# A change to a kernel

A Trainium2 kernel in raw Bass. Each change is traced through the code before it is run; then its result is given, and at the end why.

## The inputs

From the reference program:

~~~python
D_MODEL = 1024
BATCH = 1
SEQ = 256
DEPTH = 1
DEC_BATCH = 1
DEC_SEQ = 512
PAST_LEN = 128
EPS = 1e-6
NEG_INF = -1e30
N_Q_HEADS = 16
N_KV_HEADS = 4
Q_PER_KV = N_Q_HEADS // N_KV_HEADS
HEAD_DIM = 64
ATTN_WIDTH = N_Q_HEADS * HEAD_DIM
KV_WIDTH = N_KV_HEADS * HEAD_DIM
WINDOW = 128
ATTN_BLOCK = 128
ROPE_THETA = 10000.0
D_INNER = 2 * D_MODEL
SSM_HEAD_DIM = 64
N_SSM_HEADS = D_INNER // SSM_HEAD_DIM
N_SSM_GROUPS = 4
HEADS_PER_GROUP = N_SSM_HEADS // N_SSM_GROUPS
D_STATE = 128
BC_WIDTH = N_SSM_GROUPS * D_STATE
CONV_DIM = D_INNER + 2 * BC_WIDTH
CONV_W = 7
CHUNK = 128
N_EXPERT_GROUPS = 4
EXPERTS_PER_GROUP = 8
N_EXPERTS = N_EXPERT_GROUPS * EXPERTS_PER_GROUP
TOP_K = 2
D_EXPERT = 512
ROW_BLOCK = 128
PROJ_SIZES = (ATTN_WIDTH, KV_WIDTH, KV_WIDTH, D_INNER, CONV_DIM, N_SSM_HEADS, N_SSM_HEADS, D_MODEL, D_MODEL)
D_PROJ = sum(PROJ_SIZES)
kernel_name = 'hybrid_swa_ssd_hmoe_encoder'
~~~

The reference program's inputs, by name, type and shape:

~~~text
x_prompt: float32 [1, 256, 1024]
x_sample: float32 [1, 512, 1024]
norm_mix: float32 [1, 1024]
w_in: float32 [1, 1024, 8768]
q_norm: float32 [1, 64]
k_norm: float32 [1, 64]
attn_sink: float32 [1, 16]
conv_w: float32 [1, 7, 3072]
conv_b: float32 [1, 3072]
a_log_fwd: float32 [1, 32]
a_log_bwd: float32 [1, 32]
dt_bias_fwd: float32 [1, 32]
dt_bias_bwd: float32 [1, 32]
d_skip: float32 [1, 32]
ssm_norm: float32 [1, 2048]
w_out_attn: float32 [1, 1024, 1024]
w_out_ssm: float32 [1, 2048, 1024]
w_o: float32 [1, 1024, 1024]
norm_ffn: float32 [1, 1024]
w_router_group: float32 [1, 1024, 4]
b_router_group: float32 [1, 4]
w_router_expert: float32 [1, 1024, 32]
b_router_expert: float32 [1, 32]
w_gate: float32 [1, 32, 1024, 512]
w_up: float32 [1, 32, 1024, 512]
w_down: float32 [1, 32, 512, 1024]
~~~

## The kernel

This version passes the check below. Parts that the changes do not touch are left out, as marked.

~~~python
from contextlib import ExitStack, nullcontext
import concourse.bass as bass
import numpy as np
from concourse import mybir
F32 = mybir.dt.float32
I32 = mybir.dt.int32
F32R = mybir.dt.float32r
ALU = mybir.AluOpType
ACT = mybir.ActivationFunctionType
AX = mybir.AxisListType
P = 128
SEQS = (256, 512)
TOK = sum(SEQS)
NT = TOK // P
FIRST = (0, SEQS[0] // P)
TILES = tuple(n // P for n in SEQS)
D = 1024
KD = D // P
EPS = 1e-6
HQ, HKV, HD = 16, 4, 64
# ... lines 21 to 40 left out
NG, NE_G, NEXP = 4, 8, 32
DE = 512
KE = DE // P
CAP = 96
# ... lines 45 to 48 left out
BIG = 1e30
# ... lines 50 to 65 left out
C_R4 = 5 * P
C_R8 = C_R4 + NG
C_EC = C_R8 + NE_G
C_BLK = C_EC + NEXP
NBI = 16
C_NH = C_BLK + NBI
C_SLOT = C_NH + 1
C_TOK = C_SLOT + CAP
# ... lines 74 to 83 left out
R_DTB, R_ALOG, R_SKIP, R_SINK = 0, 64, 128, 160
R_BR = 176
R_FFN = R_BR + NG + NEXP
R_N = R_FFN + D
# ... lines 88 to 114 left out
def open_stage(core):
    nc, own = core.nc, ExitStack()
    def sb(name, shape, dt=F32):
        return own.enter_context(nc.sbuf_tensor(name, shape, dt))
    def sem(name):
        return own.enter_context(nc.semaphore(name))
    return own, sb, sem
def passing_semaphores(core):
    core.passing = []
    def sem(name):
        core.passing.append(core.nc.alloc_semaphore(name))
        return core.passing[-1]
# ... lines 127 to 137 left out
    last, n = None, len(lhs)
# ... lines 139 to 154 left out
    return act.activation(out, out, ACT.Exp, scale=-0.5)
# ... lines 156 to 163 left out
def norm_and_transpose(core):
    nc = core.nc
    own, sb, _ = open_stage(core)
    sem = passing_semaphores(core)
    LOADS = ((0, 1), (1, 1), (2, 2), (4, 2))
    AHEAD = 3
    with own:
# ... lines 171 to 173 left out
        rstd = sb("norm_rstd", [P, NT])
# ... lines 175 to 261 left out
def step_sizes(core):
    nc = core.nc
    own, sb, _ = open_stage(core)
    core.passed = core.passing
    sem = passing_semaphores(core)
    H2 = 2 * SH
    with own:
# ... lines 269 to 279 left out
        low_ok, sums_done, exp_in_ok, exp_ok, sumT_ok, sumT_out = (
# ... lines 281 to 284 left out
        with nc.Block() as block:
# ... lines 286 to 294 left out
            def _(pe):
                pe.wait_ge(w_low_ok, 1)
                weights = [(w_pair.high[:, k, :], w_pair.low[:, k, :]) for k in range(KD)]
# ... lines 298 to 347 left out
            def _(dve):
# ... lines 349 to 353 left out
                bias = core.row[:, R_DTB:R_DTB + H2].unsqueeze(1).to_broadcast([P, NT, H2])
# ... lines 355 to 442 left out
def ssd_groups(core):
    nc = core.nc
    own, sb, _ = open_stage(core)
    core.passed = core.passing
    sem = passing_semaphores(core)
# ... lines 448 to 459 left out
    with own:
# ... lines 461 to 478 left out
        tr_mm, tr_left, cb_mm, cb_ok = sem("ssd_tr_mm"), sem("ssd_tr_left"), sem("ssd_cb_mm"), sem("ssd_cb_ok")
        xend_ok, st_mm, st_ok, sum_ok = sem("ssd_xend_ok"), sem("ssd_st_mm"), sem("ssd_st_ok"), sem("ssd_sum_ok")
        sums_in = [sem(f"ssd_sums_in{u}") for u in range(NDEC)]
        diff_ok, capped, exp_ok, decay_ok, y_mm, y_ok = (
# ... lines 483 to 506 left out
        with nc.Block() as block:
# ... lines 508 to 689 left out
            def _(pool):
# ... lines 691 to 704 left out
                def directions(g, t):
                    pool.wait_ge(decay_ok, NT * g + t + 1)
                    both = decays[t % NDEC]
# ... lines 708 to 837 left out
def attention(core):
    nc = core.nc
    own, sb, _ = open_stage(core)
    core.passed = core.passing
    sem = passing_semaphores(core)
    NQT, NKT, NV = HQ * HD // P, HKV * HD // P, HKV * HD // P
# ... lines 844 to 848 left out
    MW = 5
# ... lines 850 to 854 left out
    for t, _ in GROUPS:
# ... lines 856 to 867 left out
    with own:
# ... lines 869 to 873 left out
        VX, SQ, SPREAD, K_COS = HKV * TOK, (HKV + NV) * TOK, (HKV + NV) * TOK + 4 * PT, (HKV + NV) * TOK + 6 * PT
# ... lines 875 to 877 left out
        spread = [part.rearrange("p (t n c) -> p t n c", t=2, n=HKV) for part in (buffers[:, SPREAD:K_COS], *square)]
# ... lines 879 to 881 left out
        mean, rstd, part = (sb(f"att_{n}", [P, NT, HKV, MW]) for n in ("mean", "rstd", "part"))
# ... lines 883 to 887 left out
        late_in, gain_in, v_in = sem("att_late_in"), sem("att_gain_in"), sem("att_v_in")
# ... lines 889 to 908 left out
        with nc.Block() as block:
            @block.sync
            def _(sp):
                def rows(at, n):
# ... lines 913 to 916 left out
                def swapped_queries(u):
                    tiles = slice(u * NQT // 2, (u + 1) * NQT // 2)
# ... lines 919 to 923 left out
                for u in range(2):
                    tiles = slice(u * NQT // 2, (u + 1) * NQT // 2)
# ... lines 926 to 937 left out
            def _(pe):
# ... lines 939 to 997 left out
                def values(g):
# ... lines 999 to 1060 left out
            def _(act):
# ... lines 1062 to 1098 left out
                def normed(g):
                    t, kv = GROUPS[g]
                    act.wait_ge(den_ok, g + 1)
                    for c in range(QPK):
                        h = QPK * kv + c
                        p = score[g % NSLOT][:, c, 1:1 + window(t)[1] * P]
                        last = act.activation(p, p, ACT.Copy, scale=den[:, t, h:h + 1])
                    last.then_inc(act_norm_ok, 1)
# ... lines 1107 to 1178 left out
            def _(dve):
# ... lines 1180 to 1230 left out
                def normed(g):
                    t, kv = GROUPS[g]
                    h = QPK * kv
                    dve.wait_ge(p_ok, QPK * g + QPK)
                    if g < ACT_NORMS:
                        dve.reciprocal(den[:, t, h:h + QPK], den[:, t, h:h + QPK]).then_inc(den_ok, 1)
                        return
                    dve.reciprocal(den[:, t, h:h + QPK], den[:, t, h:h + QPK])
                    dve.drain()
                    for c in range(QPK):
                        p = score[g % NSLOT][:, c, 1:1 + window(t)[1] * P]
                        last = dve.tensor_scalar(p, p, den[:, t, h + c:h + c + 1], None, ALU.mult)
                    last.then_inc(norm_ok, 1)
# ... lines 1244 to 1282 left out
def outputs(core):
    nc = core.nc
    own, sb, sem = open_stage(core)
    core.passed = core.passing
# ... lines 1287 to 1289 left out
    TILES_AT = {m: (m,) for m in range(CUT)} | {CUT + m: (CUT + 2 * m, CUT + 2 * m + 1) for m in range(CUT // 2)}
    MEAN_AT = max(TILES_AT) + 1
    with own:
        yb = [sb(f"ssm_yb{u}", [P, NT, P]) for u in range(2)]
        zs = [sb(f"ssm_zs{u}", [P, TOK]) for u in range(NZS)]
        square, total, rstd = sb("ssm_square", [P, TOK]), sb("ssm_total", [P, TOK]), sb("ssm_rstd", [P, TOK])
# ... lines 1296 to 1301 left out
        core.wo = core.right("mix_wo", [P, KD, D], core.mixer)
# ... lines 1303 to 1308 left out
        tr_mm, silu_ok, gated, high_ok, sq_ok, summed, y_ok = (
# ... lines 1310 to 1317 left out
        with nullcontext(core.block) as block:
# ... lines 1319 to 1376 left out
            def _(pe):
                def transposes(ct):
# ... lines 1379 to 1385 left out
                    last.then_inc(tr_mm, 1)
                def project(m):
# ... lines 1388 to 1392 left out
                    tiles = TILES_AT.get(m, ())
# ... lines 1394 to 1422 left out
            def _(act):
# ... lines 1424 to 1441 left out
                for m in range(3 * OUT):
# ... lines 1443 to 1448 left out
                    if m == MEAN_AT:
                        act.wait_ge(mean_ok, 1)
                        first_root(act, rstd[:, :], square[:, :]).then_inc(rstd_ok, 1)
# ... lines 1452 to 1456 left out
            def _(pool):
# ... lines 1458 to 1460 left out
                for m in range(3 * OUT):
                    for ct in TILES_AT.get(m, ()):
                        pool.wait_ge(sq_ok, ct + 1)
                        pool.tensor_tensor(total[:, :], total[:, :], square[:, :], ALU.add).then_inc(summed, 1)
# ... lines 1465 to 1467 left out
            def _(dve):
                def gating(ct):
                    dve.wait_ge(tr_mm, ct + 1)
# ... lines 1471 to 1476 left out
                def low(ct):
                    pair, k = y_pair(ct)
                    dve.wait_ge(high_ok, ct + 1)
                    dve.scalar_tensor_tensor(pair.low[:, k, :], zs[ct % NZS][:, :],
                                             core.feat[:, P_GSSM + ct:P_GSSM + ct + 1],
                                             pair.high[:, k, :].bitcast(F32), ALU.mult, ALU.subtract).then_inc(y_ok, 1)
                def evict(m):
# ... lines 1484 to 1499 left out
                    else:
# ... lines 1501 to 1510 left out
                        dve.tensor_tensor(merged[:, c, :], merged[:, c, :], g[:, :], ALU.add).then_inc(gates_used, 1)
                for k in range(KD):
                    dve.wait_ge(attn_high_ok, k + 1)
                    dve.tensor_tensor(attn.low[:, k, :], merged[:, k, :], attn.high[:, k, :].bitcast(F32),
                                      ALU.subtract).then_inc(attn_ok, 1)
                for m in range(3 * OUT):
# ... lines 1517 to 1527 left out
                    if m == MEAN_AT:
                        dve.wait_ge(mean_mm, 1)
                        for s in range(2):
                            last = dve.tensor_scalar(square[:, by_sequence(s)], core.bank[4 + s][:, 0:SEQS[s]], EPS,
                                                     None, ALU.add)
# ... lines 1533 to 1535 left out
def mix_and_route(core):
    nc = core.nc
    own, sb, sem = open_stage(core)
    NL = NG + NEXP
# ... lines 1540 to 1546 stand in the diff
        h2T = [sb(f"mix_h2T{u}", [P, KD, P]) for u in range(2)]
        logit = sb("r_logit", [P, NT, NL])
        g_exp, g_pick, cand4 = sb("r_g_exp", [P, NT, NG]), sb("r_g_pick", [P, NT, NG]), sb("r_cand4", [P, NT, NG])
        g_top, g_best, g_w = sb("r_g_top", [P, NT]), sb("r_g_best", [P, NT]), sb("r_g_w", [P, NT])
        spread = sb("r_spread", [P, NT, NG, NE_G])
        e_logit, cand8 = sb("r_e_logit", [P, NT, NE_G]), sb("r_cand8", [P, NT, NE_G])
        e_top, e_best = sb("r_e_top", [P, 2, NT]), sb("r_e_best", [P, NT])
        e_pick = sb("r_e_pick", [P, 2, NT, NE_G])
        ratio = sb("r_ratio", [P, NT])
        takes = core.takes
        both, before = sb("r_both", [P, NT, NEXP]), sb("r_before", [P, NT + 1, NEXP])
        ranks = sb("r_ranks", [P, 2, NT * NEXP])
        w_o_flat = wo[:, :, :].rearrange("p k n -> p (k n)")
        at_slot = w_o_flat[:, 0:2 * NT * CAP].rearrange("p (j s) -> p j s", s=CAP)
        of_expert = w_o_flat[:, 2 * NT * CAP:2 * NT * CAP + 4 * NT * NEXP].rearrange("p (j s) -> p j s", s=2 * NEXP)
        none = sb("r_none", [CAP, NEXP])
        w_high = [part for n in range(2) for part in (core.pair[n].high, core.pair[n].low)]
        w_low, m_pair = core.wo_low, core.m_pair
        x_in = [sem(f"mix_x_in{t}") for t in range(NT)]
        h2_out = [sem(f"mix_h2_out{u}") for u in range(2)]
# ... lines 1567 to 1573 stand in the diff
        exp_in_ok, exp_ok, both_ok, rank_mm, table_ok, table_mm, slots_ok = (
            sem(f"r_{n}") for n in ("exp_in_ok", "exp_ok", "both_ok", "rank_mm", "table_ok", "table_mm", "slots_ok"))
        with nullcontext(core.block) as block:
            @block.sync
            def _(sp):
                sp.wait_ge(core.gates_used, D // P)
                for t in range(NT):
# ... lines 1581 to 1586 stand in the diff
                for t in range(NT):
                    if t == NT - 2:
                        sp.wait_ge(m_low_ok, NT)
                        for c in range(3, CHUNKS):
# ... lines 1591 to 1595 left out
                    sp.wait_ge(h2_ok, t + 1)
                    sp.dma_start(core.h2_rows[t * P:(t + 1) * P, :], h2[t % 2][:, :]).then_inc(h2_out[t % 2], 16)
# ... lines 1598 to 1604 left out
            def _(pe):
                def mix(t):
                    if t >= 2:
                        pe.wait_ge(x1_ok, t - 1)
                    pe.wait_ge(m_low_ok, t + 1)
                    for k in range(KD):
# ... lines 1611 to 1613 left out
                        for j in range(2):
                            out = core.bank[(2 * t + j) % 4][:, :]
                            columns = slice(k % 2 * D + j * 512, k % 2 * D + (j + 1) * 512)
                            pe.matmul(out, high, w_high[k // 2][:, columns], start=(k == 0), stop=False)
                            pe.matmul(out, high, w_low[:, k, j * 512:(j + 1) * 512], start=False, stop=False)
# ... lines 1619 to 1625 stand in the diff
                            pe.wait_ge(tr_free, n - 1)
# ... lines 1627 to 1658 stand in the diff
                    if t >= 2:
                        act.wait_ge(mm, t - 1)
                    act.activation(m_pair[t % 2].high[:, :, :], core.mergedT[:, :, t * P:(t + 1) * P], ACT.Copy).then_inc(m_high_ok, 1)
                act.wait_ge(core.gates_used, D // P)
                merged_high(0)
                for k in range(KD):
                    if k % 2 == 0:
                        act.wait_ge(core.wo_in[k // 2], 16)
                    act.activation(w_high[k // 2][:, k % 2 * D:(k % 2 + 1) * D], wo[:, k, :], ACT.Copy)\
                        .then_inc(w_high_ok, 1)
                merged_high(1)
                for t in range(NT):
                    act.wait_ge(x1_ok, t + 1)
                    if t >= 2:
                        act.wait_ge(h2_out[t % 2], 16 * (t // 2))
                    act.activation(h2[t % 2][:, :], x[:, t, :], ACT.Square, scale=D ** -0.5,
# ... lines 1675 to 1678 left out
                    for j in range(2):
                        n = 2 * t + j
                        act.wait_ge(tr_mm, n + 1)
                        if t >= 2 and j == 0:
                            act.wait_ge(r_mm, t - 1)
                        act.activation(h2T[t % 2][:, 4 * j:4 * j + 4, :],
                                       core.bank[4 + n % 2][:, :].rearrange("p (k t) -> p k t", k=4),
# ... lines 1686 to 1694 stand in the diff
                for u in range(2):
                    pool.memset(core.e_x[u][:, :], 0.0)
                def merged_low(t):
                    pool.wait_ge(m_high_ok, t + 1)
                    pool.tensor_tensor(m_pair[t % 2].low[:, :, :], core.mergedT[:, :, t * P:(t + 1) * P],
                                       m_pair[t % 2].high[:, :, :].bitcast(F32), ALU.subtract).then_inc(m_low_ok, 1)
                for t in range(2):
                    merged_low(t)
                for t in range(NT):
                    pool.wait_ge(mean_ok, t + 1)
                    rsqrt(core, pool, rstd[:, t:t + 1], mean[:, t:t + 1]).then_inc(rstd_ok, 1)
# ... lines 1706 to 1714 left out
            def _(dve):
                for k in range(KD):
                    dve.wait_ge(w_high_ok, k + 1)
# ... lines 1718 to 1802 stand in the diff
                                         ALU.add, ALU.add).then_inc(slots_ok, 1)
                then(dve.tensor_copy(core.slot_weight[:, :], core.bank[5][0:CAP, NEXP:2 * NEXP]))
                then(dve.tensor_scalar(none[:, :], token, SEQS[0] + 1.0, NO_ROW, ALU.is_lt, ALU.mult))
                dve.scalar_tensor_tensor(core.slot_late[:, :], token, -1.0 - SEQS[0], none[:, :], ALU.add, ALU.add)
# ... lines 1807 to 1812 left out
def lower_early(dve, core, c):
    dve.wait_ge(core.e_high_ok, c + 1)
    dve.tensor_tensor(core.pair[c].low[:, :], core.raw[c], core.pair[c].high[:, :].bitcast(F32),
                      ALU.subtract).then_inc(core.e_low_ok, 1)
# ... lines 1817 to 1827 left out
def load_chunk(sp, core, e, u, c):
    into = CHUNKS * u + c
    name, k = (("w_gate", KD), ("w_up", KD), ("w_down", KE))[c // 2]
    rows = core.expert_rows(name, e, k)[:, (c % 2) * (k // 2):(c % 2 + 1) * (k // 2), :]
    sp.dma_start(core.raw[into].rearrange("p (k n) -> p k n", k=k // 2), rows).then_inc(core.raw_in[into], 16)
def experts(core):
    nc = core.nc
    own, sb, sem = open_stage(core)
# ... lines 1836 to 1839 left out
    def down(e, c, last=False):
# ... lines 1841 to 1843 left out
    with own:
# ... lines 1845 to 1851 left out
        blocks, owner = sb("e_blocks", [P, NBI, NEXP]), sb("e_owner", [P, NBI + 1])
# ... lines 1853 to 1864 left out
        def lower_chunk(dve, n, at, u, c):
            dve.wait_ge(high_ok, at + 1)
            dve.tensor_tensor(pair[n].low[:, :], core.raw[CHUNKS * u + c], pair[n].high[:, :].bitcast(F32),
                              ALU.subtract).then_inc(low_ok, 1)
        def multiply(pe, n, at, lhs, k0, ks, outs, first, last):
            pe.wait_ge(low_ok, at + 1)
            width = len(outs) * 512
# ... lines 1872 to 1904 left out
        def pe_down(pe, e, u, n, last=False):
# ... lines 1906 to 1917 left out
        def act_out(act, e, u, i, last=False):
# ... lines 1919 to 1946 left out
        def dve_rows(dve, e, u):
            for j in range(2):
                dve.wait_ge(xh_ok, 2 * e + j + 1)
                k = slice(4 * j, 4 * j + 4)
                dve.tensor_tensor(xT[u].low[:, k, :],
                                  core.bank[TURN + j][:, 0:4 * CAP].rearrange("p (k r) -> p k r", k=4),
                                  xT[u].high[:, k, :].bitcast(F32), ALU.subtract).then_inc(xl_ok, 1)
        def dve_expert(dve, e, u, first=False, last=False):
# ... lines 1955 to 1971 left out
            dve.tensor_tensor(hT[u].low[:, :, :], core.bank[ACT_T][:, 0:KE * CAP].rearrange("p (k r) -> p k r", k=KE),
                              hT[u].high[:, :, :].bitcast(F32), ALU.subtract).then_inc(hl_ok, 1)
# ... lines 1974 to 1976 left out
        def sp_expert(sp, e, u, first=False):
# ... lines 1978 to 1982 left out
        def pool_expert(pool, e):
# ... lines 1984 to 1989 left out
            for rows, out, n in ((core.slot_row, core.out[0], SEQS[0]), (core.slot_late, core.out[1], SEQS[1])):
                pool.indirect_dma_start(
                    out=out[0, :, :], out_offset=bass.IndirectOffsetOnAxis(ap=rows[:, e:e + 1], axis=0),
                    in_=y[e % 2][:, :], in_offset=None,
                    bounds_check=n - 1, oob_is_err=False, compute_op=ALU.add).then_inc(y_out[e % 2], 16)
        def overflows(dve):
            def then(*_):
                dve.drain()
            then(dve.tensor_scalar(over[:, :], core.counts[:, :], float(CAP), None, ALU.is_gt))
            for n in range(2, NBLK):
                then(dve.scalar_tensor_tensor(over[:, :], core.counts[:, :], float(n * CAP), over[:, :],
                                              ALU.is_gt, ALU.add))
            then(dve.tensor_copy(until[0][:, :], over[:, :]))
            n, step = 0, 1
            while step < NEXP:
                a, b = until[n % 2], until[(n + 1) % 2]
                then(dve.tensor_copy(b[:, 0:step], a[:, 0:step]),
                     dve.tensor_tensor(b[:, step:NEXP], a[:, step:NEXP], a[:, 0:NEXP - step], ALU.add))
                n, step = n + 1, 2 * step
            until_all = until[n % 2]
            then(dve.tensor_tensor(core.shift[:, :], until_all[:, :], over[:, :], ALU.subtract))
            then(dve.tensor_scalar(core.shift[:, :], core.shift[:, :], float(CAP), float(-CAP), ALU.mult, ALU.add))
            wide = [P, NBI, NEXP]
            then(dve.tensor_tensor(blocks[:, :, :], until_all[:, :].unsqueeze(1).to_broadcast(wide),
                                   core.const[:, C_BLK:C_BLK + NBI].unsqueeze(2).to_broadcast(wide), ALU.is_le))
# ... lines 2015 to 2021 stand in the diff
            @block.sync
            def _(sp):
                for c in range(EARLY, 4):
# ... lines 2025 to 2066 left out
            @block.vector
            def _(dve):
                dve_rows(dve, 0, 0)
                for c in range(EARLY, 4):
# ... lines 2071 to 2082 stand in the diff
    with own:
        wg, wu = sb("o_wg", [P, KD, DE]), sb("o_wu", [P, KD, DE])
        wd = sb("o_wd", [P, KE, D])
        h2, total = sb("o_h2", [P, NT, D]), sb("o_total", [P, NT, D])
# ... lines 2087 to 2093 left out
        y = sb("o_y", [CAP, D])
        rows_in, loaded, take_ok, x_mm, xt_ok, give_tr, give_ok, gate_up_mm, silu_ok, act_ok, down_mm, y_ok = (
            sem(f"o_{n}") for n in ("rows_in", "loaded", "take_ok", "x_mm", "xt_ok", "give_tr", "give_ok",
                                    "gate_up_mm", "silu_ok", "act_ok", "down_mm", "y_ok"))
# ... lines 2098 to 2103 stand in the diff
                    opening()
                with eng.Fori(0, NOV) as b:
                    with eng.If(there > b):
# ... lines 2107 to 2109 left out
        with nullcontext(core.block) as block:
            @block.sync
            def _(sp):
                def opening():
                    sp.dma_start(h2[:, :, :], core.h2_rows[0:TOK, :].rearrange("(t p) d -> p t d", p=P)).then_inc(rows_in, 16)
                    for t in range(NT):
                        sp.dma_start(total[:, t, :], core.out_tile(t)).then_inc(rows_in, 16)
                def body(b):
                    e = sp.value_load(core.overflow[0:1, bass.ds(b, 1)], min_val=0, max_val=NEXP - 1)
# ... lines 2119 to 2169 left out
            def _(dve):
                def opening():
                    wide = [P, 2 * NT, NEXP]
# ... lines 2173 to 2185 left out
                def body(b):
                    wide = [P, 2 * NT, CAP]
# ... lines 2188 to 2211 left out
                    for n in range(OUTS):
# ... lines 2213 to 2215 left out
                        dve.tensor_tensor(half, half, core.bank[n % 2][:, :], ALU.add).then_inc(out_ok, 1)
# ... lines 2217 to 2231 left out
def build(nc, d, out_prompt, out_sample, stages=None):
    core = Core()
    core.nc, core.d = nc, d
    core.out = (out_prompt, out_sample)
# ... lines 2236 to 2240 left out
    core.x_tile = lambda t: tile_rows((d["x_prompt"], d["x_sample"]), t)
    core.out_tile = lambda t: tile_rows(core.out, t)
    core.w_in = w_in
    core.w_in_cols = lambda col, width: w_in[:, :, bass.ds(col, width)]
    w_out_ssm = d["w_out_ssm"].rearrange("o (f k p) n -> (o p) f k n", p=P, f=2)
    w_out_attn = d["w_out_attn"].rearrange("o (k p) n -> (o p) k n", p=P)
    def piece_source(n):
# ... lines 2248 to 2250 left out
        columns = slice(c * P, (c + 1) * P)
        return w_out_ssm[:, f - 1, :, columns] if f else w_out_attn[:, :, columns]
    core.piece_source = piece_source
    core.y_ssd = nc.dram_tensor("y_ssd", (TOK, DI), F32, kind="Internal").ap()
    core.h2_rows = nc.dram_tensor("h2_rows", (TOK, D), F32, kind="Internal").ap()
    core.projected = nc.dram_tensor("projected", (SIDE_TILES * P, TOK), F32, kind="Internal").ap()
    core.halves = nc.dram_tensor("halves", (D, TOK), F32, kind="Internal").ap()
    core.sums = [nc.dram_tensor(f"decay_sums{u}", (SH, TOK), F32, kind="Internal").ap() for u in range(2)]
    core.expert_rows = lambda name, e, k: (d[name].rearrange("o e (p k) n -> (o e) p k n", k=k)
                                           [bass.ds(e, 1), :, :, :].rearrange("e p k n -> (e p) k n"))
    core.expert_cols = lambda name, e: (d[name].rearrange("o e (k p) n -> (o e) p k n", p=P)
                                        [bass.ds(e, 1), :, :, :].rearrange("e p k n -> (e p) k n"))
    with ExitStack() as life:
        def sb(name, shape, dt=F32, of=life):
            return of.enter_context(nc.sbuf_tensor(name, shape, dt))
        def right(name, shape, of, dt=F32):
            return of.enter_context(nc.sbuf_tensor(name, shape, dt, side="right"))
        core.const, core.feat, core.row = sb("const", [P, C_LATE]), sb("feat", [P, P_N]), sb("row", [P, R_FFN])
        core.rank, core.weight = sb("rank", [P, 2 * NT]), sb("weight", [P, 2 * NT])
        core.takes = sb("takes", [P, 2, NT, NEXP])
        core.counts, core.shift = sb("counts", [P, NEXP]), sb("shift", [P, NEXP])
        core.slot_row, core.slot_weight = sb("slot_row", [CAP, NEXP], I32), sb("slot_weight", [CAP, NEXP])
# ... lines 2273 to 2278 stand in the diff
        core.piece_sems = ([life.enter_context(nc.semaphore(f"piece_loaded{u}")) for u in range(RING)],
                           *(life.enter_context(nc.semaphore(f"piece_{n}")) for n in ("rounded", "split", "done")))
        core.wo_in = [life.enter_context(nc.semaphore(f"wo_in{j}")) for j in range(4)]
        core.gates_used = life.enter_context(nc.semaphore("out_gates_used"))
        core.params_in = life.enter_context(nc.semaphore("params_in"))
        core.w_dt_in = life.enter_context(nc.semaphore("w_dt_in"))
        with ExitStack() as moe:
            with ExitStack() as mixer:
                with ExitStack() as projections:
                    core.pieces = Pieces(core, lambda *args: sb(*args, of=projections))
                    with ExitStack() as normed:
                        core.h = Pair(lambda *args: sb(*args, of=normed), "h", [P, KD, TOK])
                        scan = normed.enter_context(ExitStack())
                        steps = scan.enter_context(ExitStack())
# ... lines 2293 to 2321 left out
                core.raw_in = [life.enter_context(nc.semaphore(f"e_raw_in{c}")) for c in range(2 * CHUNKS)]
                core.pair = [Pair(lambda *args: sb(*args, of=moe), f"e_w{n}", [P, CHUNK_COLS]) for n in range(EARLY)]
                core.e_x = [sb(f"e_x{u}", [CAP, D], of=moe) for u in range(2)]
                core.e_x_in = [life.enter_context(nc.semaphore(f"e_x_in{u}")) for u in range(2)]
                core.e_high_ok, core.e_low_ok = (life.enter_context(nc.semaphore(f"e_{n}")) for n in ("high_ok", "low_ok"))
# ... lines 2327 to 2332 left out
def kernel(**inputs):
# ... lines 2334 to 2361 left out
    outs = [nc.dram_tensor(f"out_{n}", (1, s, D), F32, kind="ExternalOutput").ap() for n, s in enumerate(SEQS)]
# ... lines 2363 to 2365 left out
~~~

## The check

Each version is built for the chip and then run in the instruction-level simulator with its race detector on. The run must end, and the outputs must be finite and agree with the reference within bounds. A version can fail by a data race, a semaphore race, a deadlock, NaN or inf, wrong values, a read of memory that it has not written, or a refusal by the build. The simulator fills memory that was never written with NaN and refuses most reads of bytes that still belong to an earlier tile.

## Change 1, to the kernel above

~~~diff
--- before.py
+++ after.py
@@ -1540,7 +1540,9 @@
     with own:
         wo = core.wo
         wr = sb("mix_wr", [P, KD, NL])
-        gain_ffn = sb("mix_gain", [P, D])
+        gain_ffn, gain_k = sb("mix_gain", [P, D]), sb("mix_gain_k", [P, KD])
+        EARLY_T = NT - 2
+        BATCHES = ((0, EARLY_T), (EARLY_T, NT))
         x = core.x1
         mean, rstd = sb("mix_mean", [P, NT]), sb("mix_rstd", [P, NT])
         h2 = [sb(f"mix_h2_{u}", [P, D]) for u in range(2)]
@@ -1567,7 +1569,7 @@
         wo_in = core.wo_in
         w_high_ok, w_low_ok, m_high_ok, m_low_ok = (
             sem(f"mix_{n}") for n in ("w_high_ok", "w_low_ok", "m_high_ok", "m_low_ok"))
-        wr_in, gain_in = sem("mix_wr_in"), sem("mix_gain_in")
+        wr_in, gain_in, wr_ok = sem("mix_wr_in"), sem("mix_gain_in"), sem("mix_wr_ok")
         mm, x1_ok, mean_ok, rstd_ok, h2_ok, tr_mm, tr_free, r_mm = (
             sem("mix_mm"), sem("mix_x1_ok"), sem("mix_mean_ok"),
             sem("mix_rstd_ok"), sem("mix_h2_ok"), sem("mix_tr_mm"), sem("mix_tr_free"), sem("mix_r_mm"))
@@ -1581,6 +1583,8 @@
                     sp.dma_start(x[:, t, :], core.x_tile(t)).then_inc(x_in[t], 16)
                 sp.dma_start(gain_ffn[:, :], core.d["rows"][R_FFN:R_N].partition_broadcast(P)).then_inc(gain_in, 16)
                 sp.dma_start(wr[:, :, :], core.d["router"].rearrange("(k p) n -> p k n", p=P)).then_inc(wr_in, 16)
+                sp.dma_start(gain_k[:, :], core.d["rows"][R_FFN:R_N].rearrange("(k p) -> p k", p=P),
+                             allow_slow_non_contiguous=True).then_inc(wr_in, 16)
                 sp.wait_ge(w_low_ok, KD)
                 for c in range(3):
                     load_chunk(sp, core, 0, 0, c)
@@ -1619,7 +1623,7 @@
                             last = pe.matmul(out, low, w_high[k // 2][:, columns], start=False, stop=(k == KD - 1))
                     last.then_inc(mm, 1)
                 def route(t):
-                    pe.wait_ge(h2_ok, t + 1)
+                    pe.wait_ge(x1_ok, t + 1)
                     for j in range(2):
                         n = 2 * t + j
                         if n >= 2:
@@ -1627,32 +1631,44 @@
                         for c in range(4):
                             k = 4 * j + c
                             last = pe.transpose(core.bank[4 + n % 2][:, c * P:(c + 1) * P],
-                                                h2[t % 2][:, k * P:(k + 1) * P], core.ident)
+                                                x[:, t, k * P:(k + 1) * P], core.ident)
                         last.then_inc(tr_mm, 1)
                     pe.wait_ge(tr_free, 2 * t + 2)
                     if t == 0:
-                        pe.wait_ge(wr_in, 16)
+                        pe.wait_ge(wr_ok, 1)
                     for k in range(KD):
-                        last = pe.matmul(core.bank[6][:, t * NL:(t + 1) * NL], h2T[t % 2][:, k, :], wr[:, k, :],
+                        last = pe.matmul(core.bank[6 if t < EARLY_T else 0][:, t * NL:(t + 1) * NL], h2T[t % 2][:, k, :], wr[:, k, :],
                                          start=(k == 0), stop=(k == KD - 1))
                     last.then_inc(r_mm, 1)
+                def ranks_of(t0, t1):
+                    pe.wait_ge(both_ok, 1 if t0 == 0 else 2)
+                    columns = slice(t0 * NEXP, t1 * NEXP)
+                    pe.matmul(core.bank[7][:, columns], core.strict, both[:, t0:t1, :].rearrange("p t e -> p (t e)"),
+                              start=True, stop=False)
+                    last = pe.matmul(core.bank[7][:, columns], core.ones,
+                                     before[:, t0:t1, :].rearrange("p t e -> p (t e)"), start=False, stop=True)
+                    if t1 == NT:
+                        last = pe.matmul(core.bank[7][:, NT * NEXP:(NT + 1) * NEXP], core.ones, before[:, NT, :],
+                                         start=True, stop=True)
+                    last.then_inc(rank_mm, 1)
+                def slots_of(t0, t1):
+                    pe.wait_ge(table_ok, 1 if t0 == 0 else 2)
+                    for t in range(t0, t1):
+                        for n in range(2):
+                            last = pe.matmul(core.bank[5][0:CAP, 0:2 * NEXP], at_slot[:, n * NT + t, :],
+                                             of_expert[:, n * NT + t, :], start=(t == 0 and n == 0),
+                                             stop=(t == NT - 1 and n == 1))
+                    last.then_inc(table_mm, 1)
                 mix(0)
                 for t in range(NT):
                     if t + 1 < NT:
                         mix(t + 1)
+                    if t == NT - 1:
+                        ranks_of(*BATCHES[0])
                     route(t)
-                pe.wait_ge(both_ok, 1)
-                pe.matmul(core.bank[7][:, 0:NT * NEXP], core.strict, both[:, :, :].rearrange("p t e -> p (t e)"),
-                          start=True, stop=False)
-                pe.matmul(core.bank[7][:, 0:NT * NEXP], core.ones, before[:, 0:NT, :].rearrange("p t e -> p (t e)"),
-                          start=False, stop=True)
-                pe.matmul(core.bank[7][:, NT * NEXP:(NT + 1) * NEXP], core.ones, before[:, NT, :],
-                          start=True, stop=True).then_inc(rank_mm, 1)
-                pe.wait_ge(table_ok, 1)
-                for j in range(2 * NT):
-                    last = pe.matmul(core.bank[5][0:CAP, 0:2 * NEXP], at_slot[:, j, :], of_expert[:, j, :],
-                                     start=(j == 0), stop=(j == 2 * NT - 1))
-                last.then_inc(table_mm, 1)
+                slots_of(*BATCHES[0])
+                for work in (ranks_of, slots_of):
+                    work(*BATCHES[1])
             @block.scalar
             def _(act):
                 def merged_high(t):
@@ -1686,9 +1702,10 @@
                                        ACT.Copy).then_inc(tr_free, 1)
                 for c in range(EARLY):
                     round_early(act, core, c)
-                act.wait_ge(exp_in_ok, 1)
-                act.activation(g_exp[:, :, :], g_exp[:, :, :], ACT.Exp)
-                act.activation(ratio[:, :], ratio[:, :], ACT.Exp).then_inc(exp_ok, 1)
+                for n, (t0, t1) in enumerate(BATCHES):
+                    act.wait_ge(exp_in_ok, n + 1)
+                    act.activation(g_exp[:, t0:t1, :], g_exp[:, t0:t1, :], ACT.Exp)
+                    act.activation(ratio[:, t0:t1], ratio[:, t0:t1], ACT.Exp).then_inc(exp_ok, 1)
             @block.gpsimd
             def _(pool):
                 pool.wait_ge(core.gates_used, D // P)
@@ -1718,85 +1735,115 @@
                     dve.tensor_tensor(w_low[:, k, :], wo[:, k, :],
                                       w_high[k // 2][:, k % 2 * D:(k % 2 + 1) * D].bitcast(F32),
                                       ALU.subtract).then_inc(w_low_ok, 1)
-                for t in range(NT):
+                def then(*_):
+                    dve.drain()
+                def residual(t):
                     dve.wait_ge(mm, t + 1)
                     dve.wait_ge(x_in[t], 16)
                     for j in range(2):
                         half = x[:, t, j * 512:(j + 1) * 512]
                         last = dve.tensor_tensor(half, core.bank[(2 * t + j) % 4][:, :], half, ALU.add)
                     last.then_inc(x1_ok, 1)
+                def normed(t):
                     dve.wait_ge(rstd_ok, t + 1)
                     if t == 0:
                         dve.wait_ge(gain_in, 16)
-                    if t >= 2:
-                        dve.wait_ge(tr_mm, 2 * t - 2)
                     dve.scalar_tensor_tensor(h2[t % 2][:, :], x[:, t, :], rstd[:, t:t + 1],
                                              gain_ffn[:, :], ALU.mult, ALU.mult).then_inc(h2_ok, 1)
-                def then(*_):
-                    dve.drain()
                 def pick(out, values, peak, order, cand, best):
-                    n = values.shape[-1]
-                    wide = [P, NT, n]
+                    tiles, n = values.shape[-2:]
+                    wide = [P, tiles, n]
                     then(dve.tensor_tensor(cand, values, peak.unsqueeze(2).to_broadcast(wide), ALU.is_equal))
                     then(dve.tensor_tensor(cand, cand, order.unsqueeze(1).to_broadcast(wide), ALU.mult))
                     then(dve.tensor_reduce(best, cand, AX.X, ALU.max))
                     then(dve.tensor_tensor(out, cand, best.unsqueeze(2).to_broadcast(wide), ALU.is_equal))
-                dve.wait_ge(r_mm, NT)
-                bias = core.row[:, R_BR:R_BR + NL].unsqueeze(1).to_broadcast([P, NT, NL])
-                then(dve.tensor_tensor(logit[:, :, :],
-                                       core.bank[6][:, 0:NT * NL].rearrange("p (t n) -> p t n", t=NT), bias, ALU.add))
-                group = logit[:, :, 0:NG]
-                then(dve.tensor_reduce(g_top[:, :], group, AX.X, ALU.max))
-                pick(g_pick[:, :, :], group, g_top[:, :], core.const[:, C_R4:C_R4 + NG], cand4[:, :, :], g_best[:, :])
-                then(dve.tensor_tensor(g_exp[:, :, :], group, g_top[:, :].unsqueeze(2).to_broadcast([P, NT, NG]),
-                                       ALU.subtract))
-                wide = [P, NT, NG, NE_G]
-                then(dve.tensor_tensor(spread[:, :, :, :],
-                                       logit[:, :, NG:NL].rearrange("p t (g e) -> p t g e", g=NG),
-                                       g_pick[:, :, :].unsqueeze(3).to_broadcast(wide), ALU.mult))
-                then(dve.tensor_reduce(e_logit[:, :, :], spread[:, :, :, :].rearrange("p t g e -> p t e g"),
-                                       AX.X, ALU.add))
-                for n in range(2):
-                    then(dve.tensor_reduce(e_top[:, n, :], e_logit[:, :, :], AX.X, ALU.max))
-                    pick(e_pick[:, n], e_logit[:, :, :], e_top[:, n, :], core.const[:, C_R8:C_R8 + NE_G],
-                         cand8[:, :, :], e_best[:, :])
-                    then(dve.tensor_tensor(takes[:, n].rearrange("p t (g e) -> p t g e", g=NG),
-                                           g_pick[:, :, :].unsqueeze(3).to_broadcast(wide),
-                                           e_pick[:, n].unsqueeze(2).to_broadcast(wide), ALU.mult))
-                    if n == 0:
-                        then(dve.scalar_tensor_tensor(e_logit[:, :, :], e_pick[:, 0], -BIG, e_logit[:, :, :],
-                                                      ALU.mult, ALU.add))
-                dve.tensor_tensor(ratio[:, :], e_top[:, 1, :], e_top[:, 0, :], ALU.subtract).then_inc(exp_in_ok, 1)
-                then(dve.tensor_tensor(both[:, :, :], takes[:, 0], takes[:, 1], ALU.add),
-                     dve.memset(before[:, 0, :], 0.0))
+                def choices(t0, t1):
+                    ts, n = slice(t0, t1), t1 - t0
+                    dve.wait_ge(r_mm, t1)
+                    then(dve.tensor_tensor(logit[:, ts, :],
+                                           core.bank[6 if t0 == 0 else 0][:, t0 * NL:t1 * NL].rearrange("p (t n) -> p t n", t=n),
+                                           rstd[:, ts].unsqueeze(2).to_broadcast([P, n, NL]), ALU.mult))
+                    then(dve.tensor_tensor(logit[:, ts, :], logit[:, ts, :],
+                                           core.row[:, R_BR:R_BR + NL].unsqueeze(1).to_broadcast([P, n, NL]), ALU.add))
+                    group = logit[:, ts, 0:NG]
+                    then(dve.tensor_reduce(g_top[:, ts], group, AX.X, ALU.max))
+                    pick(g_pick[:, ts, :], group, g_top[:, ts], core.const[:, C_R4:C_R4 + NG], cand4[:, ts, :],
+                         g_best[:, ts])
+                    then(dve.tensor_tensor(g_exp[:, ts, :], group, g_top[:, ts].unsqueeze(2).to_broadcast([P, n, NG]),
+                                           ALU.subtract))
+                    wide = [P, n, NG, NE_G]
+                    then(dve.tensor_tensor(spread[:, ts, :, :],
+                                           logit[:, ts, NG:NL].rearrange("p t (g e) -> p t g e", g=NG),
+                                           g_pick[:, ts, :].unsqueeze(3).to_broadcast(wide), ALU.mult))
+                    then(dve.tensor_reduce(e_logit[:, ts, :], spread[:, ts, :, :].rearrange("p t g e -> p t e g"),
+                                           AX.X, ALU.add))
+                    for c in range(2):
+                        then(dve.tensor_reduce(e_top[:, c, ts], e_logit[:, ts, :], AX.X, ALU.max))
+                        pick(e_pick[:, c, ts], e_logit[:, ts, :], e_top[:, c, ts], core.const[:, C_R8:C_R8 + NE_G],
+                             cand8[:, ts, :], e_best[:, ts])
+                        then(dve.tensor_tensor(takes[:, c, ts].rearrange("p t (g e) -> p t g e", g=NG),
+                                               g_pick[:, ts, :].unsqueeze(3).to_broadcast(wide),
+                                               e_pick[:, c, ts].unsqueeze(2).to_broadcast(wide), ALU.mult))
+                        if c == 0:
+                            then(dve.scalar_tensor_tensor(e_logit[:, ts, :], e_pick[:, 0, ts], -BIG, e_logit[:, ts, :],
+                                                          ALU.mult, ALU.add))
+                    dve.tensor_tensor(ratio[:, ts], e_top[:, 1, ts], e_top[:, 0, ts], ALU.subtract).then_inc(exp_in_ok, 1)
+                    then(dve.tensor_tensor(both[:, ts, :], takes[:, 0, ts], takes[:, 1, ts], ALU.add))
+                    if t0 == 0:
+                        then(dve.memset(before[:, 0, :], 0.0))
+                    for t in range(t0, t1):
+                        last = dve.tensor_tensor(before[:, t + 1, :], before[:, t, :], both[:, t, :], ALU.add)
+                        if t + 1 < t1:
+                            dve.drain()
+                    last.then_inc(both_ok, 1)
+                    dve.drain()
+                def weights(n, t0, t1):
+                    ts, pairs = slice(t0, t1), [P, t1 - t0, NEXP]
+                    for c in range(2):
+                        dve.tensor_tensor(of_expert[:, c * NT + t0:c * NT + t1, 0:NEXP], takes[:, c, ts],
+                                          core.const[:, C_TOK + t0:C_TOK + t1].unsqueeze(2).to_broadcast(pairs), ALU.mult)
+                    dve.wait_ge(exp_ok, n + 1)
+                    then(dve.tensor_reduce(g_w[:, ts], g_exp[:, ts, :], AX.X, ALU.add))
+                    then(dve.scalar_tensor_tensor(g_w[:, ts], ratio[:, ts], 1.0, g_w[:, ts], ALU.add, ALU.mult))
+                    then(dve.reciprocal(core.weight[:, ts], g_w[:, ts]))
+                    then(dve.tensor_tensor(core.weight[:, NT + t0:NT + t1], core.weight[:, ts], ratio[:, ts], ALU.mult))
+                    for c in range(2):
+                        dve.tensor_tensor(of_expert[:, c * NT + t0:c * NT + t1, NEXP:2 * NEXP], takes[:, c, ts],
+                                          core.weight[:, c * NT + t0:c * NT + t1].unsqueeze(2).to_broadcast(pairs), ALU.mult)
+                def slots_at(n, t0, t1):
+                    ts, width = slice(t0, t1), (t1 - t0) * NEXP
+                    columns = slice(t0 * NEXP, t1 * NEXP)
+                    dve.wait_ge(rank_mm, n + 1)
+                    then(dve.tensor_tensor(ranks[:, :, columns], takes[:, :, ts, :].rearrange("p n t e -> p n (t e)"),
+                                           core.bank[7][:, columns].unsqueeze(1).to_broadcast([P, 2, width]), ALU.mult))
+                    for c in range(2):
+                        last = dve.tensor_reduce(core.rank[:, c * NT + t0:c * NT + t1],
+                                                 ranks[:, c, columns].rearrange("p (t e) -> p t e", e=NEXP), AX.X, ALU.add)
+                    dve.drain()
+                    slots = [P, t1 - t0, CAP]
+                    for c in range(2):
+                        last = dve.tensor_tensor(
+                            at_slot[:, c * NT + t0:c * NT + t1, :],
+                            core.const[:, C_SLOT:C_SLOT + CAP].unsqueeze(1).to_broadcast(slots),
+                            core.rank[:, c * NT + t0:c * NT + t1].unsqueeze(2).to_broadcast(slots), ALU.is_equal)
+                    last.then_inc(table_ok, 1)
+                dve.wait_ge(wr_in, 32)
+                for k in range(KD):
+                    last = dve.tensor_scalar(wr[:, k, :], wr[:, k, :], gain_k[:, k:k + 1], None, ALU.mult)
+                last.then_inc(wr_ok, 1)
                 for t in range(NT):
-                    last = dve.tensor_tensor(before[:, t + 1, :], before[:, t, :], both[:, t, :], ALU.add)
-                    if t + 1 < NT:
-                        dve.drain()
-                last.then_inc(both_ok, 1)
-                pairs = [P, 2 * NT, NEXP]
-                taken = takes[:, :, :, :].rearrange("p n t e -> p (n t) e")
-                then(dve.tensor_tensor(of_expert[:, :, 0:NEXP], taken,
-                                       core.const[:, C_TOK:C_TOK + 2 * NT].unsqueeze(2).to_broadcast(pairs), ALU.mult))
-                dve.wait_ge(exp_ok, 1)
-                then(dve.tensor_reduce(g_w[:, :], g_exp[:, :, :], AX.X, ALU.add))
-                then(dve.scalar_tensor_tensor(g_w[:, :], ratio[:, :], 1.0, g_w[:, :], ALU.add, ALU.mult))
-                then(dve.reciprocal(core.weight[:, 0:NT], g_w[:, :]))
-                then(dve.tensor_tensor(core.weight[:, NT:2 * NT], core.weight[:, 0:NT], ratio[:, :], ALU.mult))
-                then(dve.tensor_tensor(of_expert[:, :, NEXP:2 * NEXP], taken,
-                                       core.weight[:, :].unsqueeze(2).to_broadcast(pairs), ALU.mult))
-                dve.wait_ge(rank_mm, 1)
-                then(dve.tensor_tensor(ranks[:, :, :], takes[:, :, :, :].rearrange("p n t e -> p n (t e)"),
-                                       core.bank[7][:, 0:NT * NEXP].unsqueeze(1).to_broadcast([P, 2, NT * NEXP]),
-                                       ALU.mult))
-                then(dve.tensor_reduce(core.rank[:, :], ranks[:, :, :].rearrange("p n (t e) -> p (n t) e", e=NEXP),
-                                       AX.X, ALU.add))
-                slots = [P, 2 * NT, CAP]
-                dve.tensor_tensor(at_slot[:, :, :], core.const[:, C_SLOT:C_SLOT + CAP].unsqueeze(1).to_broadcast(slots),
-                                  core.rank[:, :].unsqueeze(2).to_broadcast(slots), ALU.is_equal).then_inc(table_ok, 1)
+                    residual(t)
+                    normed(t)
+                    if t == EARLY_T:
+                        choices(*BATCHES[0])
+                for n, (t0, t1) in enumerate(BATCHES):
+                    if n:
+                        choices(t0, t1)
+                    weights(n, t0, t1)
+                    slots_at(n, t0, t1)
                 dve.tensor_copy(core.counts[:, :], core.bank[7][:, NT * NEXP:(NT + 1) * NEXP])
                 lower_early(dve, core, 0)
-                dve.wait_ge(table_mm, 1)
+                dve.wait_ge(table_mm, 2)
                 token = core.bank[5][0:CAP, 0:NEXP]
                 then(dve.tensor_scalar(none[:, :], token, 0.0, NO_ROW, ALU.is_equal, ALU.mult))
                 dve.scalar_tensor_tensor(core.slot_row[:, :], token, -1.0, none[:, :],
@@ -2015,7 +2062,7 @@
             then(dve.tensor_reduce(owner[:, 0:NBI], blocks[:, :, :], AX.X, ALU.add))
             then(dve.tensor_scalar(owner[:, 0:NBI], owner[:, 0:NBI], float(NEXP - 1), None, ALU.min),
                  dve.tensor_copy(owner[:, NBI:NBI + 1], until_all[:, NEXP - 1:NEXP]))
-            dve.tensor_copy(core.overflow[:, :], owner[0:1, :])
+            dve.tensor_copy(core.overflow[:, :], owner[0:1, :]).then_inc(core.over_ok, 1)
         LAST = NEXP // 2 - 1
         END = [slot(0, c) for c in range(2)]
         with nullcontext(core.block) as block:
@@ -2071,12 +2118,12 @@
                     lower_chunk(dve, c, c, 0, c)
                 dve_expert(dve, 0, 0, first=True)
                 dve_expert(dve, 1, 1)
-                overflows(dve)
                 with dve.Fori(1, LAST) as i:
                     for u in range(2):
                         dve_expert(dve, 2 * i + u, u)
                 dve_expert(dve, NEXP - 2, 0)
                 dve_expert(dve, NEXP - 1, 1, last=True)
+                overflows(dve)
 def overflow_blocks(core):
     nc = core.nc
     own, sb, sem = open_stage(core)
@@ -2098,6 +2145,7 @@
         out_mm, out_ok, all_ok, stored = (sem(f"o_{n}") for n in ("out_mm", "out_ok", "all_ok", "stored"))
         OUTS = 2 * NT
         def each_block(eng, body, opening=None, closing=None):
+            eng.wait_ge(core.over_ok, 1)
             there = eng.value_load(core.overflow[0:1, NBI:NBI + 1], min_val=0, max_val=NOV)
             with eng.If(there > 0):
                 if opening:
@@ -2273,6 +2321,7 @@
         core.slot_late = sb("slot_late", [CAP, NEXP], I32)
         core.overflow = sb("overflow", [1, NBI + 1], I32)
         core.x1_out = life.enter_context(nc.semaphore("x1_out"))
+        core.over_ok = life.enter_context(nc.semaphore("over_ok"))
         core.bank = [life.enter_context(nc.psum_tensor(f"bank{n}", [P, 512], F32)) for n in range(8)]
         core.ident, core.upper, core.lower, core.strict, core.ones = (
             core.const[:, c:c + P] for c in (C_ID, C_UP, C_LO, C_SU, C_ONE))
~~~

### Trace

1. The diff, in order.
- Allocations: `gain_k` [P, 8]; `EARLY_T` = 4; `BATCHES` = (0,4), (4,6). Semaphore `wr_ok`.
- SP: a second DMA on `wr_in`, into `gain_k`.
- PE `route`: waits `x1_ok`, transposes `x` instead of `h2`, waits `wr_ok`, and writes logits to bank 6 (t<4) or bank 0 (t=4,5).
- PE `ranks_of`/`slots_of`: banks 7 and 5, per batch. `ranks_of` of batch 0 goes before `route(5)`.
- ACT: two exp rounds on `g_exp`, `ratio`.
- DVE: `wr` scaled in place; the `tr_mm` wait is dropped; `choices`, `weights`, `slots_at` run per batch; `table_mm` is awaited at 2.
- `overflows` moves behind the last expert; `over_ok` is new and awaited in `each_block`.

2. `wr` and `gain_k`. SP issues both DMAs on `wr_in`, each adding 16, before its `w_low_ok` wait. DVE does `wait_ge(wr_in, 32)`, the full sum, so neither partial count matters. `gain_k[p,k]` takes row element k*128+p, the same split as `wr`. The `tensor_scalar` takes a [P,1] fp32 pointer operand in SBUF, which is legal. PE reads `wr` after `wr_ok` 1, set on the last of eight in-order DVE writes. The source is strided, 1024 single elements, with the slow-access flag given; descriptors stay far below the limit. Growth is 32 bytes.

3. Dropped wait `tr_mm` on `h2`. PE no longer reads `h2`. Remaining reader: the store with `h2_out`. For t=2, ACT waits `h2_out[0]` >= 16 before `Square` into `h2[0]`; DVE then waits `rstd_ok` 3, which follows `mean_ok` 3. For t=5, `h2_out[1]` >= 32 covers the stores of tiles 1 and 3. The chain from ACT through Pool to DVE orders the write. Closed.

4. PE reads `x[:, t]`. `residual(t)` increments `x1_ok` on its second half, and DVE is in order. `normed` and `Square` only read `x`. The scale works out: (x·gain·wr)·rstd equals h2·wr, and the bias is added after the product. `rstd` for tiles 0..3 is covered by `rstd_ok` 5 in `normed(4)`, and for tiles 4, 5 by 6. Whether a load in the omitted lines reuses `x` memory cannot be seen.

5. Can bank 0 collide with the mix? `mix(t)` uses banks (2t+j)%4: mix(4) takes 0 and 1, mix(5) takes 2 and 3. PE order is mix(5), route(4). `route(4)` waits `x1_ok` 5, so DVE has read bank 0. Logits land in columns 144:180 and 180:216. The `start` of route(5) clears bits over the whole bank by the Trainium skill's PSUM page, but the group of route(4) is complete and its data stays. DVE reads bank 0 after `r_mm` 6. When DVE reads bank 6 (after `r_mm` 4), PE is past its last bank 6 write. DVE `residual(5)` reads banks 2 and 3. No pair shares a bank at once.

6. Bank 7. Batch 0: columns 0:128, `both_ok` 1, `rank_mm` 1. Batch 1: 128:192 and 192:224 after `both_ok` 2. Could PE write batch 1 while DVE reads batch 0? DVE order is choices(0), residual(5), normed(5), weights(0), slots_at(0), choices(1). `both_ok` 2 comes from choices(1), after `slots_at(0)` read the bank. Inside batch 1 the third matmul's `start` follows a completed group. `counts` is copied after `rank_mm` 2.

7. Bank 5. Its last transposes are n=11 in route(5); `tr_free` 12 is awaited there before anything else. `slots_of` batch 0 starts the group at t=0, n=0; between the batches PE writes only bank 7, so bits survive. Batch 1 adds with `start=False` and stops at t=5, n=1. DVE reads at `table_mm` 2, the sum of both. A wait on `table_mm` in the omitted lines cannot be checked.

8. Deadlock. DVE at t=4 waits `mm` 5 (mix(4), before route(3)), then in `choices` `r_mm` 4. route(3) needs `x1_ok` 4 and `tr_free` 8, from ACT's t=3 turn, which needs only `x1_ok` 4 and `h2_out`. No step of DVE after choices(0) is needed. PE at t=5 waits `both_ok` 1, given in choices(0), then `x1_ok` 6, given by residual(5); residual(5) needs mix(5), already issued. ACT reaches `exp_in_ok` after tr_mm 12, from route(5), which precedes `slots_of`. DVE waits `exp_ok` 1 in weights(0): ACT is free by then. `round_early` needs chunks below `EARLY`; `range(EARLY, 4)` and pair 0, 1 use do not fix `EARLY`, but SP issues chunks 3 and up after `m_low_ok` 6, which does not wait for exp. The last trip, `exp_in_ok` 2 then `exp_ok` 2, has no cycle.

9. Do the two batches touch the same bytes? DVE's choices(1) writes `both[4:6]`, `before[5]`, `before[6]`, while PE's batch 0 read `both[0:4]`, `before[0:4]`. `before[4]` comes from batch 0's last trip, followed by a drain. ACT's exp on tiles 0..3 is apart from DVE's writes on tiles 4, 5. `at_slot` and `of_expert` rows c*6+t for t 4, 5 are apart from PE's reads of t 0..3. Both lie in `wo`, elements 0:1920, whose readers ended with the `w_high_ok` and `w_low` loops.

10. DVE read-after-write: the vector page says program order does not protect it. In `choices`, each dependent result goes through `then`; `before[t]` is drained between trips. `ratio` reads drained `e_top`. In `weights`, `core.weight` is drained before its reads. In `slots_at`, a drain stands between the two reduces and `is_equal`. `table_ok` sits on the last of two in-order writes, and the `of_expert` writes lie before the drain. Closed.

11. Shapes and values. `values.shape[-2:]` gives (4,4) or (2,4), and (n,8) for experts. The rearrange of `takes[:, :, ts, :]` merges t stride 32 with e stride 1, legal. Token constants: both picks now use `C_TOK + t0`, where before columns 0:12 served. The table maps a slot to a token through `token - 1`, so pick 1 must carry the same token number as pick 0; the constants themselves are left out. `ranks` multiplies one SBUF and one PSUM input, within the one-PSUM-input rule.

12. `overflows`. It reads `core.counts`, a lifetime buffer, and its own `over`, `until`, `blocks`, `owner`. The last copy writes `core.overflow` and increments `over_ok`; all engines wait for 1 before `value_load`, and the buffer fills shown in `opening` sit inside the `If`. `core.shift` is drained before DVE reads it later. The semaphore has one increment, so no ambiguity. `over_ok` is created in `build` before any stage. Closed.

13. No fault found. The riskiest new access is the logits of tiles 4 and 5 in bank 0, recently a mix accumulator; `pe.wait_ge(x1_ok, t + 1)` at t=4 closes it. Residual doubt: omitted reuse of `x` memory, and unseen waits on changed counts. The forecast is that the version will pass.

Verdict before the run: it passes the check (chance of passing: 80 in 100).

### Result

The version passed the check.

## Why change 1 passed

A near version failed with a data race:

~~~text
PsumBankConflict: PSUM bank conflict (core 0): PE WRITE(bank6) and the earlier DVE READ(bank6) both use PSUM bank 6, partitions 0-31, and nothing orders them: the earlier instruction is DVE instruction #972 and engine PE is only synchronized with DVE instructions through #970.
Prior Instruction I-11333 : DVE TensorTensor wait:S[mix_r_mm]>=4 out=[dt.float32@r_logit_set:[[216, 128], [1, 144]]] in=[dt.float32@bank6_set:[[512, 128], [1, 144]], dt.float32@mix_rstd_set:[[6, 128], [1, 4], [0, 36]]] op=AluOpType.mult 
[cut]
~~~

From that version to this one:

~~~diff
--- before.py
+++ after.py
@@ -1638,5 +1638,5 @@
                         pe.wait_ge(wr_ok, 1)
                     for k in range(KD):
-                        last = pe.matmul(core.bank[6][:, t * NL:(t + 1) * NL], h2T[t % 2][:, k, :], wr[:, k, :],
+                        last = pe.matmul(core.bank[6 if t < EARLY_T else 0][:, t * NL:(t + 1) * NL], h2T[t % 2][:, k, :], wr[:, k, :],
                                          start=(k == 0), stop=(k == KD - 1))
                     last.then_inc(r_mm, 1)
@@ -1762,5 +1762,5 @@
                     dve.wait_ge(r_mm, t1)
                     then(dve.tensor_tensor(logit[:, ts, :],
-                                           core.bank[6][:, t0 * NL:t1 * NL].rearrange("p (t n) -> p t n", t=n),
+                                           core.bank[6 if t0 == 0 else 0][:, t0 * NL:t1 * NL].rearrange("p (t n) -> p t n", t=n),
                                            rstd[:, ts].unsqueeze(2).to_broadcast([P, n, NL]), ALU.mult))
                     then(dve.tensor_tensor(logit[:, ts, :], logit[:, ts, :],
@@ -2063,5 +2063,5 @@
             then(dve.tensor_scalar(owner[:, 0:NBI], owner[:, 0:NBI], float(NEXP - 1), None, ALU.min),
                  dve.tensor_copy(owner[:, NBI:NBI + 1], until_all[:, NEXP - 1:NEXP]))
-            dve.tensor_copy(core.overflow[:, :], owner[0:1, :])
+            dve.tensor_copy(core.overflow[:, :], owner[0:1, :]).then_inc(core.over_ok, 1)
         LAST = NEXP // 2 - 1
         END = [slot(0, c) for c in range(2)]
@@ -2146,4 +2146,5 @@
         OUTS = 2 * NT
         def each_block(eng, body, opening=None, closing=None):
+            eng.wait_ge(core.over_ok, 1)
             there = eng.value_load(core.overflow[0:1, NBI:NBI + 1], min_val=0, max_val=NOV)
             with eng.If(there > 0):
@@ -2321,4 +2322,5 @@
         core.overflow = sb("overflow", [1, NBI + 1], I32)
         core.x1_out = life.enter_context(nc.semaphore("x1_out"))
+        core.over_ok = life.enter_context(nc.semaphore("over_ok"))
         core.bank = [life.enter_context(nc.psum_tensor(f"bank{n}", [P, 512], F32)) for n in range(8)]
         core.ident, core.upper, core.lower, core.strict, core.ones = (
~~~

The riskiest new access is the router matmul of tiles 4 and 5. DVE runs `residual(4)`, `normed(4)`, then `choices(0, 4)`, which reads the logits of tiles 0 to 3 after `r_mm` 4. PE may start `route(4)` at `x1_ok` 5, given by `residual(4)` before that read; the further waits printed in `route(4)`, on `tr_free`, come from ACT's copies and do not depend on that read.

The near version kept all logits in bank 6. Its message names the PE write, the DVE read waiting `mix_r_mm` >= 4, and PE synchronized only through #970 while the read is #972. Different columns do not help: the PSUM skill page keeps engines apart by bank and 32-partition quadrant, and that rule decides the case together with the message.

`core.bank[6 if t < EARLY_T else 0]`, matched in `choices`, moves the late write. By `r_mm` 4, PE has finished with bank 6. Bank 0 is free too: its last accumulator, mix(4), was read in `residual(4)`, and `pe.wait_ge(x1_ok, t + 1)` asks for 5. mix(5) uses banks 2 and 3, and DVE next reads bank 0 at `r_mm` 6. In the original kernel one read at `r_mm` NT covered bank 6.

On a chip. No chip run of this version is shown, and a pass in the simulator leaves that open.

The trace in hindsight. The forecast was right. Step 5 decided it: bank 6 is finished at `r_mm` 4, and bank 0 is released by `x1_ok` 5.

Step 7 is false in "`tr_free` 12 is awaited there before anything else": route(5) first waits `x1_ok` 6 and issues its transposes; the wait stands before the router matmuls. Step 8 is false in "which needs only `x1_ok` 4 and `h2_out`": ACT at t=3 also waits `tr_mm` 7 and 8, `r_mm` 2 and, in `merged_high(5)`, `mm` 4, all from earlier PE work, so no cycle arises.

The doubts on reuse of `x`, unseen `table_mm` waits, `EARLY` and the token constants rested on left-out lines; the pass settles them for the simulator.

To carry over. When one late read of a PSUM bank is split into batches, check whether the producer can write the next batch into the same bank while the first is read; disjoint columns do not separate two engines.
